# A change to a kernel

A Trainium2 kernel in raw Bass. Each change is traced through the code before it is run; then its result is given, and at the end why.

## The inputs

From the reference program:

~~~python
D_MODEL = 1024
BATCH = 1
SEQ = 256
DEPTH = 2
HEAD_DIM = 64
N_HEADS = D_MODEL // HEAD_DIM
D_FF = 4 * D_MODEL
DECAY_LORA = 64
AAA_LORA = 64
GATE_LORA = 160
N_SHIFT_MIX = 6
BLOCK_Q = 128
N_A_LAYERS = DEPTH // 2
N_B_LAYERS = DEPTH - N_A_LAYERS
NORM_EPS = 1e-6
GN_EPS = 64e-5
N_MIXERS = 2
NEG = -1e30
D_FF_2 = 4 * D_MODEL
RET_HEADS = 4
RET_DK = D_MODEL // RET_HEADS
RET_DV = 2 * RET_DK
RET_CHUNK = 128
RET_THETA = 10000.0
RET_IN = 2 * RET_HEADS * RET_DK + 2 * RET_HEADS * RET_DV
MOBA_HEADS = 8
MOBA_DH = D_MODEL // MOBA_HEADS
MOBA_BLOCK = 256
MOBA_TOPK = 3
MOBA_QCHUNK = 8
ROPE_THETA = 500000.0
ROPE_DIM = MOBA_DH // 4
MOBA_IN = 3 * MOBA_HEADS * MOBA_DH
_drawn_inputs = setup_inputs
def setup_inputs(seed=0):
    out = dict(first_inputs(seed))
    for name, value in second_inputs(seed + 1).items():
        if name != "x":
            out[name + "_2"] = value
    return out
def setup_inputs(seed=0):
    import zlib
    import numpy as np
    out = dict(_drawn_inputs(seed))
    spreads = {}
    factors = {'rwkv_w1': 8.0,
     'rwkv_w2': 8.0,
     'rwkv_a0': 2.977,
     'rwkv_a1': 3.052,
     'rwkv_a2': 3.171,
     'rwkv_k_k': 4.025,
     'rwkv_lnx_w': 2.787,
     'rwkv_lnx_b': 5.155,
     'kv_norm_g': 2.99,
     'k_norm_g': 5.84,
     'attn_norm_g': 5.918,
     'q_norm_g': 6.089,
     'ln_mlp_post_1_2': 2.787,
     'ln_mix_post_1_2': 2.904}
    for name, (base, spread) in spreads.items():
        noise = np.random.default_rng([zlib.crc32(name.encode()), seed]).standard_normal(out[name].shape)
        drawn = base * np.exp(spread * noise) if base else spread * noise
        out[name] = __import__('jax').numpy.asarray(drawn.astype(out[name].dtype))
    for name, factor in factors.items():
        out[name] = (out[name] * factor).astype(out[name].dtype)
    return out
~~~

## The kernel

This version passes the check below. Parts that the changes do not touch are left out, as marked.

~~~python
from contextlib import ExitStack
import numpy as np
import concourse.bass as bass
from concourse import mybir
F32 = mybir.dt.float32
F32R = mybir.dt.float32r
ACT = mybir.ActivationFunctionType
ALU = mybir.AluOpType
AXX = mybir.AxisListType.X
P = 128
D = 1024
T = 256
FF = 4096
MT = T // P
KT = D // P
RAW_RING, SPLIT_RING = 4, 2
UK, UN = 4, 512
NH = 16
HD = 64
LORA, GATE = 64, 160
RET_H, RET_DV = 4, 512
# ... lines 22 to 50 left out
U0, CHUNK0, READ_COUNT, UNITS = plan()
# ... lines 52 to 55 left out
TURNS = [("rwkv", "rwkv_norm_g", 8, True, 0), ("rwo", None, 8, False, 0), ("mlp0", "mlp_norm_g0", 8, True, 0),
# ... lines 57 to 61 left out
def turn_counts():
    turned, split, normed, b, s, n = [], [], [], 0, 0, 0
    for name, _, kt, norm, _ in TURNS:
# ... lines 65 to 67 left out
        b += kt // 2 if name != "attn" else 0
        s += kt // 2 if name != "rwkv" else 0
        n += 1 if norm else 0
    return turned, split, normed
TURNED0, SPLIT0, NORM0 = turn_counts()
RESIDUALS = {"rwkv": 0, "mlp0": 4, "kv": 8, "mlp1": 12, "ret": 16, "mlp2": 20, "moba": 24, "mlp3": 28}
ROOTS = {"rwkv": 0, "kv": 1, "ret": 2, "moba": 3}
FEEDS = ("mlp0", "kv", "attn", "mlp1", "ret", "mlp2", "moba", "mlp3")
def turn_bank(name, b):
    return (6, 7, 4, 5)[b] if name in FEEDS else 4 + b % 4
def constants():
    f = np.float32
    i = np.arange(P)
# ... lines 81 to 98 stand in the diff
    h = np.arange(RET_H, dtype=f)
    lg = np.log(1.0 - 2.0 ** (-5.0 - h.astype(np.float64)))
    t = np.arange(T)
# ... lines 102 to 109 left out
    c["rope_cos"] = np.concatenate([np.cos(a2), np.cos(a2)], 0).astype(f)
    c["rope_sin"] = np.concatenate([-np.sin(a2), np.sin(a2)], 0).astype(f)
    perm = np.zeros((P, ROPE), f)
    j = np.arange(ROPE)
# ... lines 114 to 120 stand in the diff
            return ctx.enter_context(nc.sbuf_tensor(name, shape, dt))
        def sem(name):
            return ctx.enter_context(nc.semaphore(name))
        X = sb("X", [P, MT, D])
        raw = sb("raw", [P, RAW_RING, UK, UN])
# ... lines 126 to 130 left out
        keep = {n: sb(f"c_{n}", list(a[n].shape)) for n in CONST_KEEP if n != "causal"}
        ident = keep["ident"]
# ... lines 133 to 138 left out
        psum = [ctx.enter_context(nc.psum_tensor(f"bank{i}", [P, 512], F32)) for i in range(8)]
        def at(off, *dims):
            n = int(np.prod(dims))
            assert off + n <= NA, (off, dims)
            v = arena[:, off:off + n]
            names = "abcd"[:len(dims)]
            if len(dims) == 1:
                return v
            return v.rearrange(f"p ({' '.join(names)}) -> p {' '.join(names)}", **dict(zip(names, dims)))
        def gain(name, k):
            i = VECS.index(name)
            return vecs[:, i, k:k + 1]
# ... lines 151 to 160 left out
        state_scale = small[:, 64:72]
# ... lines 162 to 170 left out
        rT, kT, V, G = at(14592, KT, T), at(16640, KT, T), at(18688, MT, D), at(20736, MT, D)
        tw, ta, sga, sgb = at(22784, T), at(23040, T), at(23296, T), at(23552, T)
        k16 = kT.rearrange("p k (c t) -> p (k c) t", c=2)
        sT, aT, lwT = at(0, KT, T), at(2080, KT, T), at(4128, KT, T)
        LW = P + 1
        Lx = at(6176, KT * 2, LW)
        E1, E2 = at(8240, KT * 2, LW), at(0, KT * 2, LW)
        kkT, sqT, rn = at(10496, KT, T), at(12544, KT, T), at(22784, T)
# ... lines 179 to 190 stand in the diff
        LNROW = raw[:, 3].rearrange("p (i k) n -> p i (k n)", i=2)
        ones, mids = at(24064, P), small[:, 104:120].unsqueeze(2)
# ... lines 193 to 215 left out
        hi_done, lo_done, unit_used = sem("hi_done"), sem("lo_done"), sem("unit_used")
        acc_read = {"act": sem("acc_read_act"), "dve": sem("acc_read_dve")}
# ... lines 218 to 225 left out
        turned, turned_hi, turned_lo, hT_ready = sem("turned"), sem("turned_hi"), sem("turned_lo"), sem("hT_ready")
        residual, eps_ready = sem("residual"), sem("eps_ready")
        row_ready, half_done = sem("row_ready"), sem("half_done")
        pss_done, pms_done, psd_done, ptmp_done = (sem(n) for n in (
            "pss_done", "pms_done", "psd_done", "ptmp_done"))
        up_done, up_low, up_sum, square_done, h_hi, h_lo = (sem(n) for n in (
            "up_done", "up_low", "up_sum", "square_done", "h_hi", "h_lo"))
        dve_step, pool_step = sem("dve_step"), sem("pool_step")
        first_mixed, first_hi, first_lo, mixed, mix_hi, mix_lo, lora1, lora1_act, lora2, lora2_read = (sem(n) for n in (
            "first_mixed", "first_hi", "first_lo", "mixed", "mix_hi", "mix_lo", "lora1", "lora1_act", "lora2", "lora2_read"))
        lw_ready, centred, exps_ready, sq_ready, sums_ready, sums_ms, sums_sd, rn_ready, rn_spread, spread_read = (
            sem(n) for n in ("lw_ready", "centred", "exps_ready", "sq_ready", "sums_ready", "sums_ms", "sums_sd",
# ... lines 238 to 251 stand in the diff
            "f_prod", "f_z", "f_abs", "f_ln", "negc_ready", "zeroed", "bias_in"))
        logits, masked, maxed, expd, e_turned, pt_ready, av_prod, att_out = (sem(n) for n in (
            "logits", "masked", "maxed", "expd", "e_turned", "pt_ready", "av_prod", "att_out"))
        rope_swapped, rope_cos, roped = sem("rope_swapped"), sem("rope_cos"), sem("roped")
        rotated, scores, decayed, ret_prod, ret_ss, ret_ms, ret_sd, ret_out = (sem(n) for n in (
# ... lines 257 to 261 left out
        def _(sp):
# ... lines 263 to 300 left out
        def _(act):
# ... lines 302 to 307 left out
            def hi_upto(n):
                while done[0] < min(n, UNITS):
                    hi_unit(done[0])
                    done[0] += 1
# ... lines 312 to 334 left out
            def turn_hi(name, banks=None):
                i = TI[name]
                _, g, kt, _, half = TURNS[i]
                for b in banks or range(kt // 2):
# ... lines 339 to 341 left out
                    src = bank_kt(turn_bank(name, b))
# ... lines 343 to 364 left out
            def by_token(dst, func=ACT.Copy):
                return lambda n, j, b: act.activation(dst[:, j, n * UN:(n + 1) * UN], b[:, :], func,
                                                      scale=norm_rstd[:, j:j + 1])
# ... lines 368 to 491 left out
            act.activation(E1, Lx, ACT.Exp).then_inc(exps_ready, 1)
            act.activation(E2, Lx, ACT.Exp, scale=-1.0).then_inc(exps_ready, 1)
            act.activation(state_scale, state_scale, ACT.Exp).then_inc(scale_ready, 1)
            act.wait_ge(prepared, 1)
            head_squares(0, kkT)
            read_chunk("v", 1, by_token_plain(V))
            for b in range(4):
                act.wait_ge(lora2, 8 + b + 1)
                act.activation(G[:, b // 2, (b % 2) * UN:(b % 2 + 1) * UN], psum[4 + b][:, :], ACT.Copy)\
                    .then_inc(lora2_read, 1)
# ... lines 502 to 507 stand in the diff
                act.wait_ge(y_centred, r + 1)
# ... lines 509 to 542 stand in the diff
            hi_upto(U0["rwo"] + 4 + 1)
            turn_hi("mlp0", (0, 1))
            hi_upto(U0["rwo"] + 4 + 2)
            turn_hi("mlp0", (2, 3))
# ... lines 547 to 643 left out
        def _(dve):
            done = [0]
            steps = [0]
            def step(ins):
                steps[0] += 1
                ins.then_inc(dve_step, 1)
                dve.wait_ge(dve_step, steps[0])
# ... lines 651 to 782 left out
            def att_norm(a0, g, dh, O):
# ... lines 784 to 789 left out
                src = psum[6 + g % 2][:, :].rearrange("p (h m d) -> p m h d", h=per, m=MT)
# ... lines 791 to 888 left out
            dve.scalar_tensor_tensor(kT, sqT, 1.0, kT, ALU.add, ALU.mult).then_inc(prepared, 1)
            lo_upto(11)
            for b in range(4):
# ... lines 892 to 894 left out
                ins.then_inc(spread_read, 1)
            dve.wait_ge(spread_read, 4)
            lo_upto(12)
            dve.wait_ge(exps_ready, 2)
            kk16 = kkT.rearrange("p k (c t) -> p (k c) t", c=2)
            r16 = rT.rearrange("p k (c t) -> p (k c) t", c=2)
# ... lines 901 to 920 stand in the diff
                if part == 0:
                    dve.wait_ge(y_ready, 2 * r + 2)
                    step(dve.tensor_reduce(gn_mean, y, AXX, ALU.add))
                    step(dve.tensor_scalar(gn_mean, gn_mean, 1.0 / HD, None, ALU.mult))
                elif part == 1:
                    dve.tensor_tensor(y, y, gn_mean.unsqueeze(2).broadcast_to((P, 8, HD)), ALU.subtract)\
                        .then_inc(y_centred, 1)
                elif part == 2:
                    dve.wait_ge(y_squared, r + 1)
                    step(dve.tensor_reduce(gn_var, YQ.rearrange("p (h d) -> p h d", h=8), AXX, ALU.add))
                    dve.tensor_scalar(gn_var, gn_var, 1.0 / HD, GN_EPS, ALU.mult, ALU.add).then_inc(gn_ms, 1)
                elif part == 3:
                    dve.wait_ge(gn_sd, r + 1)
                    step(dve.reciprocal(gn_var, gn_var))
                    step(dve.tensor_tensor(y, y, gn_var.unsqueeze(2).broadcast_to((P, 8, HD)), ALU.mult))
                elif part == 4:
                    dve.wait_ge(gate_ready, r + 1)
                    step(dve.tensor_tensor(y2, y2, G[:, r // 2, (r % 2) * UN:(r % 2 + 1) * UN], ALU.mult))
# ... lines 939 to 997 stand in the diff
            for part in range(3, 6):
                group_norm(3, part)
            turn_lo("rwo", (2, 3))
# ... lines 1001 to 1059 left out
            for i, (name, dst) in enumerate((("rq", rQ), ("rk", rK))):
                for n in range(2):
# ... lines 1062 to 1065 left out
                    for j in range(2):
                        h, s = 2 * n + j, j
                        src = bank_kt((g % 2) * 2 + j)
# ... lines 1069 to 1160 left out
        def _(pool):
            pool.wait_ge(const_in, 16 * (len(CONST_KEEP) - 2))
            pool.wait_ge(lora2, 12)
            pool.dma_start(SPREAD.rearrange("p k f -> p (k f)"), a["head_spread"]).then_inc(spread_in, 16)
# ... lines 1165 to 1170 stand in the diff
                v3 = v.rearrange("p (h d) -> p h d", h=8)
                bs = bonus[:, c * NH + (r % 2) * 8:c * NH + (r % 2) * 8 + 8]
                pool.wait_ge(y_prod, 2 * r + 2)
                if c == 0:
                    pool.wait_ge(state_prod, 2 * r + 2)
                pool.tensor_tensor(v3, v3, bs.unsqueeze(2).broadcast_to((P, 8, HD)), ALU.mult).then_inc(pool_step, 1)
                pool.wait_ge(pool_step, n + 1)
                pool.tensor_tensor(v, v, LNROW[:, 1, cols], ALU.add).then_inc(pool_step, 1)
                pool.wait_ge(pool_step, n + 2)
# ... lines 1180 to 1192 stand in the diff
            pool.wait_ge(h_lo, 4 * MLP_STEPS)
            pool.dma_start(wf.rearrange("p k n -> p (k n)"), a["wf"]).then_inc(fox_in, 16)
            pool.dma_start(fbias[0:NH, :], a["f_bias"]).then_inc(fox_in, 16)
            pool.dma_start(fCAUSAL, a["causal"]).then_inc(fox_in, 16)
            pool.dma_start(SPREAD.rearrange("p k f -> p (k f)"), a["head_spread"]).then_inc(spread_in, 16)
            pool.memset(fKP, 0.0).then_inc(zeroed, 1)
            pool.wait_ge(spread_read, 12)
# ... lines 1200 to 1219 left out
        def _(pe):
# ... lines 1221 to 1261 left out
            def chunk(name, n, form, half=0, kts=KT, ready=None, mid=None, by_rows=False):
# ... lines 1263 to 1307 left out
            def mlp(i, after):
                b, name, t0 = U0[f"mlp{i}"], f"mlp{i}", 4 * MLP_STEPS * i
                def up(u, j, kg):
                    pe.wait_ge(lo_done, u + 1)
                    for f in range(UK):
                        t = 4 * j + f
                        bank = psum[up_bank(t)]
# ... lines 1315 to 1461 left out
            pe.wait_ge(const_in, 16 * (len(CONST_KEEP) - 2))
            head_sums(0, KKSQ)
# ... lines 1464 to 1509 stand in the diff
                            ins = pe.matmul(psum[7][:, 16 * cq + 2 * p:16 * cq + 2 * p + 2],
# ... lines 1511 to 1579 stand in the diff
            turn("rwo", Y, (0, 1))
# ... lines 1581 to 1590 left out
            chunk("fq", 0, "feature", 1, ready=lambda b: pe.wait_ge(turned_lo, SPLIT0[TI["fo"]]))
# ... lines 1592 to 1696 left out
def laid_out(i):
# ... lines 1698 to 1707 left out
    rows = {"lnx_w": f["rwkv_lnx_w"][0], "lnx_b": f["rwkv_lnx_b"][0]}
# ... lines 1709 to 1715 left out
    cols = np.arange(D).reshape(RET_H, P, 2).transpose(0, 2, 1).reshape(-1)
    ret, mo = f["w_in_0_2"], f["w_in_1_2"]
# ... lines 1718 to 1739 left out
~~~

## The check

Each version is built for the chip and then run in the instruction-level simulator with its race detector on. The run must end, and the outputs must be finite and agree with the reference within bounds. A version can fail by a data race, a semaphore race, a deadlock, NaN or inf, wrong values, a read of memory that it has not written, or a refusal by the build. The simulator fills memory that was never written with NaN and refuses most reads of bytes that still belong to an earlier tile.

## Change 1, to the kernel above

~~~diff
--- before.py
+++ after.py
@@ -81,18 +81,18 @@
     c = {"ident": np.eye(P, dtype=f)}
     strict = (i[:, None] < i[None, :]).astype(f)
     incl = (i[:, None] <= i[None, :]).astype(f)
-    c["pair_masks"] = np.concatenate([strict, incl, strict, incl], 1)
+    c["pair_masks"] = np.concatenate([strict, incl, incl], 1)
+    j = np.arange(HD)
     lm = []
-    for m in (1, 2, 4, 8, 16, 32, 64):
-        b = i // m
+    for m in (1, 2, 4, 8, 16, 32):
+        b = j // m
         lm.append(((b[:, None] % 2 == 1) & (b[None, :] == b[:, None] - 1)).astype(f))
-    c["first_mask"] = -lm[0].T
-    c["level_masks"] = np.concatenate(lm[1:], 1)
+    half = [strict[0:HD, 0:HD], -lm[0].T, -lm[0], np.eye(HD, dtype=f)] + lm[1:]
+    c["scan_masks"] = np.tile(np.concatenate(half, 1), (2, 1))
     c["head_window"] = np.zeros((P, 142), f)
     c["head_window"][i, 14 + i // HD] = 1.0
     c["head_spread"] = (i[:, None] == np.arange(D)[None, :] // HD).astype(f)
     c["head_blocks"] = (i[:, None] // HD == i[None, :] // HD).astype(f)
-    c["head_halves"] = np.stack([(i // HD == 0), (i // HD == 1)], 1).astype(f)
     c["ones_row"] = np.ones((1, KT * T), f)
     causal = np.where(i[:, None] >= i[None, :], 0.0, NEG).astype(f)
     c["causal"] = np.concatenate([causal, np.zeros((P, P), f), causal], 1)
@@ -114,7 +114,7 @@
     perm[(j + ROPE // 2) % ROPE, j] = 1.0
     c["rope_swap"] = perm
     return c
-CONST_KEEP = ["ident", "pair_masks", "first_mask", "level_masks", "head_window", "head_blocks", "head_halves", "causal"]
+CONST_KEEP = ["ident", "pair_masks", "scan_masks", "head_window", "head_blocks", "causal"]
 def build(nc, a, out):
     with ExitStack() as ctx:
         def sb(name, shape, dt=F32):
@@ -179,12 +179,14 @@
         AR = at(4128, KT * 2, 2, P)
         BE = aT
         Y = at(0, MT, D)
-        M = [at(8240 + 2048 * l, 4, 512) for l in range(2)]
-        TI_ = [at(12336 + 512 * l, 4, P) for l in range(2)]
-        TT_ = [at(13360 + 512 * l, 4, P) for l in range(2)]
-        PM = [at(14384 + 512 * l, 4, P) for l in range(2)]
+        MB, X2, TI_, TT_ = (at(10496 + 1024 * i, 2, KT, HD) for i in range(4))
+        PM = [at(1024, 2, KT, HD), at(8240, 2, KT, HD)]
+        M2 = [at(14592, 4, 3, P), raw[:, 2].rearrange("p k n -> p (k n)")[:, UN:4 * UN].rearrange(
+            "p (h b t) -> p h b t", h=4, b=3)]
+        KB = at(9264, 4, P)
         KKSQ = at(14592, KT, T)
         SA = [at(22784 + 256 * l, 256) for l in range(2)]
+        SR = [at(16128 + 256 * l, 256) for l in range(2)]
         S0 = at(23296, KT, P)
         BONUS = raw[:, 2].rearrange("p k (a t) -> p (k a) t", a=2)
         YQ = raw[:, 2, 0]
@@ -238,14 +240,17 @@
                              "rn_ready", "rn_spread", "spread_read"))
         bonus_prod, bonus_sum, bonus_read, prepared, rho_ready, scale_ready = (sem(n) for n in (
             "bonus_prod", "bonus_sum", "bonus_read", "prepared", "rho_ready", "scale_ready"))
-        pair_prod, pair_masked, first_ready, first_turned, inv_ready, half_prod, half_masked, step_prod, \
-            rhs_prod, rhs_ready, sa_prod, sa_ready, y_prod, y_ready, keys_turned, keys_ready, state_prod, \
+        pair_prod, pair_masked, half_prod, half_masked, inv_prod, inv_doubled, step_prod, doubled = (sem(n) for n in (
+            "pair_prod", "pair_masked", "half_prod", "half_masked", "inv_prod", "inv_doubled", "step_prod", "doubled"))
+        beta_prod, beta_ready, turn_prod, ti_ready, tt_half, tt_ready, corner_prod, corner_ready, p1_prod, p1_ready, \
+            t12_prod, t12_ready, t22_ready = (sem(n) for n in (
+                "beta_prod", "beta_ready", "turn_prod", "ti_ready", "tt_half", "tt_ready", "corner_prod",
+                "corner_ready", "p1_prod", "p1_ready", "t12_prod", "t12_ready", "t22_ready"))
+        rhs_prod, rhs_ready, sa_prod, sa_ready, y_prod, y_ready, keys_turned, keys_ready, state_prod, \
             state_ready = (sem(n) for n in (
-                "pair_prod", "pair_masked", "first_ready", "first_turned", "inv_ready", "half_prod",
-                "half_masked", "step_prod", "rhs_prod", "rhs_ready", "sa_prod", "sa_ready", "y_prod", "y_ready",
+                "rhs_prod", "rhs_ready", "sa_prod", "sa_ready", "y_prod", "y_ready",
                 "keys_turned", "keys_ready", "state_prod", "state_ready"))
         kappa_ready, cleared = sem("kappa_ready"), sem("cleared")
-        doubled, inv_prod, inv_doubled = sem("doubled"), sem("inv_prod"), sem("inv_doubled")
         y_centred, y_squared, gn_ms, gn_sd, y_done, gate_ready = (sem(n) for n in (
             "y_centred", "y_squared", "gn_ms", "gn_sd", "y_done", "gate_ready"))
         f_prod, f_z, f_abs, f_ln, negc_ready, zeroed, bias_in = (sem(n) for n in (
@@ -502,6 +507,13 @@
             hi_upto(U0["r"] + 2)
             head_roots(0)
             read_chunk("r", 0, by_feature(rT))
+            hi_upto(U0["r"] + 4)
+            def corner(c):
+                for f in range(2):
+                    act.wait_ge(corner_prod, 2 * c + f + 1)
+                    act.activation(X2[0:HD, f], psum[f][0:HD, :].rearrange("p (h s) -> p h s", h=KT), ACT.Copy)\
+                        .then_inc(corner_ready, 1)
+            corner(0)
             read_chunk("r", 1, by_feature(rT))
             hi_upto(U0["rwo"] + 2)
             def group_norm(r):
@@ -509,34 +521,37 @@
                 act.activation(YQ, Y[:, r // 2, (r % 2) * UN:(r % 2 + 1) * UN], ACT.Square).then_inc(y_squared, 1)
                 act.wait_ge(gn_ms, r + 1)
                 act.activation(gn_var, gn_var, ACT.Sqrt).then_inc(gn_sd, 1)
-            for r in range(4):
-                c = r // 2
-                for l in range(2):
-                    gi = 2 * r + l
-                    act.wait_ge(first_turned, gi + 1)
-                    act.activation(TI_[l], psum[2 + l][:, :].rearrange("p (h s) -> p h s", h=4), ACT.Copy)\
-                        .then_inc(inv_ready, 1)
-                if r >= 1:
-                    group_norm(r - 1)
-                if r == 0:
+            for c in range(2):
+                if c == 0:
                     act.wait_ge(bonus_sum, 1)
                     act.activation(bonus, psum[7][:, 0:32], ACT.Copy).then_inc(bonus_read, 1)
-                for l in range(2):
-                    act.wait_ge(rhs_prod, 2 * r + l + 1)
-                    act.activation(SA[l], psum[6 + l][:, 0:256], ACT.Copy, scale=-1.0).then_inc(rhs_ready, 1)
-                for l in range(2):
-                    act.wait_ge(sa_prod, 2 * r + l + 1)
-                    act.activation(SA[l], psum[6 + l][:, 0:256], ACT.Copy).then_inc(sa_ready, 1)
-                for l in range(2):
-                    q = (2 * r + l) % 4
-                    act.wait_ge(y_prod, 2 * r + l + 1)
-                    act.activation(Y[:, c, q * 256:(q + 1) * 256], psum[6 + l][:, 0:256], ACT.Copy)\
-                        .then_inc(y_ready, 1)
-                if c == 0:
-                    for l in range(2):
-                        act.wait_ge(keys_turned, 2 * r + l + 1)
-                        act.activation(PM[l], psum[l][:, :].rearrange("p (h s) -> p h s", h=4), ACT.Copy)\
+                else:
+                    corner(1)
+                    group_norm(0)
+                    group_norm(1)
+                for f in range(2):
+                    act.wait_ge(p1_prod, 2 * c + f + 1)
+                    act.activation(X2[HD:P, f], psum[f][HD:P, :].rearrange("p (h s) -> p h s", h=KT), ACT.Copy)\
+                        .then_inc(p1_ready, 1)
+                for f in range(2):
+                    act.wait_ge(t12_prod, 2 * c + f + 1)
+                    act.activation(PM[c][HD:P, f], TT_[HD:P, f], ACT.Copy).then_inc(t22_ready, 1)
+                    act.activation(PM[c][0:HD, f], psum[2 + f][0:HD, :].rearrange("p (h s) -> p h s", h=KT),
+                                   ACT.Copy, scale=-1.0).then_inc(t12_ready, 1)
+                for g in range(4):
+                    G_ = 4 * c + g
+                    act.wait_ge(rhs_prod, G_ + 1)
+                    act.activation(SR[g % 2], psum[4][:, 0:256], ACT.Copy, scale=-1.0).then_inc(rhs_ready, 1)
+                    if c == 0:
+                        act.wait_ge(keys_turned, g + 1)
+                        act.activation(KB, psum[6][:, :].rearrange("p (h s) -> p h s", h=4), ACT.Copy)\
                             .then_inc(keys_ready, 1)
+                    act.wait_ge(sa_prod, G_ + 1)
+                    act.activation(SA[g % 2], psum[4][:, 256:512], ACT.Copy).then_inc(sa_ready, 1)
+                    if c and g == 3:
+                        group_norm(2)
+                    act.wait_ge(y_prod, G_ + 1)
+                    act.activation(Y[:, c, g * 256:(g + 1) * 256], psum[5][:, 0:256], ACT.Copy).then_inc(y_ready, 1)
             turn_hi("rwo", (0, 1))
             group_norm(3)
             turn_hi("rwo", (2, 3))
@@ -901,20 +916,53 @@
             b16 = BE.rearrange("p k (c t) -> p (k c) t", c=2)
             step(dve.tensor_tensor(aT, kkT, aT, ALU.mult))
             dve.tensor_tensor(b16, b16, E2[:, :, 1:LW], ALU.mult).then_inc(prepared, 1)
-            dve.tensor_tensor(AR[:, :, 0], kk16, E1[:, :, 0:P], ALU.mult)
-            for n in range(2):
-                dve.wait_ge(acc_read["act"], READ_COUNT[CHUNK0["r"] + n][1])
-                q = slice(n * KT, (n + 1) * KT)
-                dve.tensor_tensor(AR[:, q, 1], r16[:, q], E1[:, q, 1:LW], ALU.mult).then_inc(rho_ready, 1)
-            dve.wait_ge(rho_ready, 2)
-            for blk in range(4):
-                ins = dve.memset(M[0][HD:P, :, blk * P:blk * P + HD], 0.0)
-            step(ins)
+            dve.tensor_tensor(AR[:, :, 0], kk16, E1[:, :, 0:P], ALU.mult).then_inc(prepared, 1)
             dve.wait_ge(scale_ready, 1)
             dve.wait_ge(const_in, 16 * (len(CONST_KEEP) - 2))
-            first4 = keep["first_mask"][:, :].unsqueeze(1).broadcast_to((P, 4, P))
-            ident4 = ident[:, :].unsqueeze(1).broadcast_to((P, 4, P))
-            pm = keep["pair_masks"]
+            masks = keep["scan_masks"][:, :].rearrange("p (i s) -> p i s", s=HD)
+            pm = keep["pair_masks"][:, :].rearrange("p (b t) -> p b t", b=3)
+            def eight(i):
+                return masks[:, i:i + 1].broadcast_to((P, KT, HD))
+            def bank8(b):
+                return psum[b][:, :].rearrange("p (h s) -> p h s", h=KT)
+            def prepare(c):
+                for f in range(2):
+                    dve.wait_ge(beta_prod, 2 * c + f + 1)
+                    dve.tensor_tensor(MB[:, f], bank8(4 + f), eight(0), ALU.mult).then_inc(beta_ready, 1)
+                for f in range(2):
+                    dve.wait_ge(turn_prod, 2 * c + f + 1)
+                    step(dve.tensor_tensor(TI_[:, f], bank8(6 + f), eight(2), ALU.mult))
+                    dve.tensor_tensor(TI_[:, f], TI_[:, f], eight(3), ALU.add).then_inc(ti_ready, 1)
+            def level(c, i, work):
+                for f in range(2):
+                    n = 10 * c + 2 * i + f
+                    dve.wait_ge(half_prod, n + 1)
+                    dve.tensor_tensor(PM[c][:, f], bank8(f), eight(4 + i), ALU.mult).then_inc(half_masked, 1)
+                work(i)
+                for f in range(2):
+                    n = 10 * c + 2 * i + f
+                    dve.wait_ge(inv_prod, n + 1)
+                    dve.tensor_tensor(TI_[:, f], TI_[:, f], bank8(2 + f), ALU.subtract).then_inc(inv_doubled, 1)
+                    dve.wait_ge(step_prod, n + 1)
+                    dve.tensor_tensor(TT_[:, f], TT_[:, f], bank8(4 + f), ALU.subtract).then_inc(doubled, 1)
+            def pair_mask(c, g):
+                G_ = 4 * c + g
+                if G_ >= 2:
+                    dve.wait_ge(y_prod, G_ - 1)
+                if c == 0 and g < 2:
+                    dve.wait_ge(cleared, g + 1)
+                for h in range(4):
+                    dve.wait_ge(pair_prod, 4 * G_ + h + 1)
+                    b = psum[h][:, 0:3 * P].rearrange("p (b t) -> p b t", b=3)
+                    for rows, ts in ((slice(0, HD), slice(0, HD)), (slice(0, P), slice(HD, P))):
+                        ins = dve.tensor_tensor(M2[g % 2][rows, h, :, ts], b[rows, :, ts], pm[rows, :, ts], ALU.mult)
+                    ins.then_inc(pair_masked, 1)
+            def state(g):
+                dve.wait_ge(state_prod, g + 1)
+                for pp in range(2):
+                    p = 2 * g + pp
+                    dve.scalar_tensor_tensor(S0[:, p], psum[7][:, pp * P:(pp + 1) * P], state_scale[:, p:p + 1],
+                                             keep["head_blocks"][:, :], ALU.mult, ALU.mult).then_inc(state_ready, 1)
             def group_norm(r, part):
                 y2 = Y[:, r // 2, (r % 2) * UN:(r % 2 + 1) * UN]
                 y = y2.rearrange("p (h d) -> p h d", h=8)
@@ -939,59 +987,41 @@
                 else:
                     dve.tensor_tensor(y2, y2, V[:, r // 2, (r % 2) * UN:(r % 2 + 1) * UN], ALU.add)\
                         .then_inc(y_done, 1)
-            for r in range(4):
-                c = r // 2
-                for l in range(2):
-                    gi = 2 * r + l
-                    if gi == 1:
-                        dve.wait_ge(cleared, 4)
-                    for h in range(4):
-                        b = psum[4 * l + h]
-                        dve.wait_ge(pair_prod, 4 * gi + h + 1)
-                        for rows, ts in ((slice(0, HD), slice(0, HD)), (slice(0, P), slice(HD, P))):
-                            m4, b4, k4 = (x[rows].rearrange("p (b t) -> p b t", b=4)[:, :, ts]
-                                          for x in (M[l][:, h], b[:, :], pm[:, :]))
-                            ins = dve.tensor_tensor(m4, b4, k4, ALU.mult)
-                        ins.then_inc(pair_masked, 1)
-                    dve.wait_ge(pair_masked, 4 * gi + 4)
-                    step(dve.tensor_tensor(TT_[l], M[l][:, :, 0:P], first4, ALU.mult))
-                    dve.tensor_tensor(TT_[l], TT_[l], ident4, ALU.add).then_inc(first_ready, 1)
-                if r == 0:
+            def first_work(i):
+                if i < 2:
+                    dve.wait_ge(acc_read["act"], READ_COUNT[CHUNK0["r"] + i][1])
+                    q = slice(i * KT, (i + 1) * KT)
+                    dve.tensor_tensor(AR[:, q, 1], r16[:, q], E1[:, q, 1:LW], ALU.mult).then_inc(rho_ready, 1)
+                elif i == 2:
+                    dve.wait_ge(rho_ready, 2)
+                    dve.wait_ge(kappa_ready, 1)
+                    dve.wait_ge(lo_done, U0["rwo"])
+                    for p in range(KT):
+                        ins = dve.scalar_tensor_tensor(BONUS[:, p].rearrange("p (c t) -> p c t", c=2),
+                                                       AR[:, 2 * p:2 * p + 2, 1], gain("r_k", p),
+                                                       k16[:, 2 * p:2 * p + 2], ALU.mult, ALU.mult)
+                    ins.then_inc(bonus_prod, 1)
+                elif i == 3:
                     lo_upto(U0["rwo"] + 2)
-                for i in range(6):
-                    lm = keep["level_masks"][:, i * P:(i + 1) * P].unsqueeze(1).broadcast_to((P, 4, P))
-                    for l in range(2):
-                        n = 12 * r + 2 * i + l
-                        dve.wait_ge(half_prod, n + 1)
-                        dve.tensor_tensor(PM[l], psum[l][:, :].rearrange("p (h s) -> p h s", h=4), lm, ALU.mult)\
-                            .then_inc(half_masked, 1)
-                    if r >= 1:
-                        group_norm(r - 1, i)
-                    elif i == 0:
-                        dve.wait_ge(kappa_ready, 1)
-                        dve.wait_ge(lo_done, U0["rwo"])
-                        for p in range(KT):
-                            ins = dve.scalar_tensor_tensor(BONUS[:, p].rearrange("p (c t) -> p c t", c=2),
-                                                           AR[:, 2 * p:2 * p + 2, 1], gain("r_k", p),
-                                                           k16[:, 2 * p:2 * p + 2], ALU.mult, ALU.mult)
-                        ins.then_inc(bonus_prod, 1)
-                    for l in range(2):
-                        n = 12 * r + 2 * i + l
-                        if i < 5:
-                            dve.wait_ge(inv_prod, 10 * r + 2 * i + l + 1)
-                            dve.tensor_tensor(TI_[l], TI_[l], psum[2 + l][:, :].rearrange("p (h s) -> p h s", h=4),
-                                              ALU.subtract).then_inc(inv_doubled, 1)
-                        dve.wait_ge(step_prod, n + 1)
-                        dve.tensor_tensor(TT_[l], TT_[l], psum[4 + l][:, :].rearrange("p (h s) -> p h s", h=4),
-                                          ALU.subtract).then_inc(doubled, 1)
+            def norm_work(i):
+                for r, part in ([(0, 0), (0, 1)], [(0, 2), (0, 3), (0, 4)], [(0, 5), (1, 0), (1, 1)],
+                                [(1, 2), (1, 3)], [(1, 4), (1, 5)])[i]:
+                    group_norm(r, part)
+            prepare(0)
+            dve.wait_ge(kappa_ready, 1)
+            for c in range(2):
+                if c:
+                    prepare(1)
+                for i in range(5):
+                    level(c, i, norm_work if c else first_work)
+                for g in range(4):
+                    pair_mask(c, g)
+                    if c == 0 and g:
+                        state(g - 1)
                 if c == 0:
-                    for l in range(2):
-                        p0 = 2 * (2 * r + l)
-                        dve.wait_ge(state_prod, 2 * r + l + 1)
-                        for pp in range(2):
-                            dve.scalar_tensor_tensor(S0[:, p0 + pp], psum[2 + l][:, pp * P:(pp + 1) * P],
-                                                     state_scale[:, p0 + pp:p0 + pp + 1], keep["head_blocks"][:, :],
-                                                     ALU.mult, ALU.mult).then_inc(state_ready, 1)
+                    state(3)
+            for part in range(6):
+                group_norm(2, part)
             for part in range(3):
                 group_norm(3, part)
             turn_lo("rwo", (0, 1))
@@ -1165,6 +1195,15 @@
             pool.wait_ge(prepared, 2)
             pool.wait_ge(exps_ready, 2)
             pool.tensor_tensor(k16, k16, E2[:, :, 1:LW], ALU.mult).then_inc(kappa_ready, 1)
+            def first_turn(c):
+                masks = keep["scan_masks"][:, :].rearrange("p (i s) -> p i s", s=HD)
+                for f in range(2):
+                    pool.wait_ge(beta_ready, 2 * c + f + 1)
+                    pool.tensor_tensor(TT_[:, f], MB[:, f], masks[:, 1:2].broadcast_to((P, KT, HD)), ALU.mult)\
+                        .then_inc(tt_half, 1)
+                    pool.wait_ge(tt_half, 2 * c + f + 1)
+                    pool.tensor_tensor(TT_[:, f], TT_[:, f], masks[:, 3:4].broadcast_to((P, KT, HD)), ALU.add)\
+                        .then_inc(tt_ready, 1)
             def gate(r):
                 c, cols, n = r // 2, slice((r % 2) * UN, (r % 2 + 1) * UN), 3 * r
                 v, gt = V[:, c, cols], G[:, c, cols]
@@ -1180,13 +1219,15 @@
                 pool.tensor_tensor(v, v, gt, ALU.mult).then_inc(pool_step, 1)
                 pool.wait_ge(pool_step, n + 3)
                 pool.tensor_tensor(gt, gt, LNROW[:, 0, cols], ALU.mult).then_inc(gate_ready, 1)
+            first_turn(0)
             pool.wait_ge(rho_ready, 2)
-            for blk in range(4):
-                pool.memset(M[1][:, :, blk * P:blk * P + HD], 0.0).then_inc(cleared, 1)
+            pool.memset(M2[0][HD:P, :, :, 0:HD].rearrange("p h b t -> p (h b) t"), 0.0).then_inc(cleared, 1)
             pool.wait_ge(lo_done, U0["rwo"])
             for i in range(2):
                 pool.dma_start(LNROW[:, i], a[ROWS[i]].partition_broadcast(P)).then_inc(lnrow_in, 16)
             pool.wait_ge(bonus_read, 1)
+            pool.memset(M2[1][HD:P, :, :, 0:HD].rearrange("p h b t -> p (h b) t"), 0.0).then_inc(cleared, 1)
+            first_turn(1)
             pool.wait_ge(lnrow_in, 32)
             for r in range(4):
                 gate(r)
@@ -1464,46 +1505,82 @@
             chunk("r", 0, "feature", 0, ready=lambda b: pe.wait_ge(mix_lo, 2))
             pe.wait_ge(lora2_read, 12)
             head_spread(0, rn)
-            chunk("r", 1, "feature", 0)
-            pe.wait_ge(spread_read, 4)
-            pe.wait_ge(prepared, 3)
-            pe.wait_ge(kappa_ready, 1)
-            pe.wait_ge(rho_ready, 1)
-            for r in range(4):
-                c = r // 2
-                if r:
-                    pe.wait_ge(rho_ready, 2)
-                    pe.wait_ge(y_ready, 2 * r)
-                    pe.wait_ge(state_ready, 4 * min(r, 2))
-                for l in range(2):
-                    gi = 2 * r + l
-                    p0 = 2 * (gi % 4)
-                    for pp in range(2):
-                        if gi == 0 and pp == 1:
-                            pe.wait_ge(acc_read["act"], READ_COUNT[CHUNK0["r"] + 1][1])
-                        for s, src in enumerate((BE, kT)):
-                            for f in range(2):
-                                half = slice(f * HD, (f + 1) * HD)
-                                ins = pe.matmul(psum[4 * l + 2 * pp + f][:, s * T:(s + 1) * T],
-                                                src[half, p0 + pp, c * P:(c + 1) * P], AR[half, (p0 + pp) * 2 + c],
-                                                start=(s == 0), stop=(s == 1))
-                                if s:
-                                    ins.then_inc(pair_prod, 1)
-                for i in range(6):
-                    for l in range(2):
+            def half_tiles(c, f, blk):
+                rows, ts = slice(f * HD, (f + 1) * HD), slice(c * P + blk * HD, c * P + (blk + 1) * HD)
+                return rows, ts, slice(blk * HD, (blk + 1) * HD)
+            def prepare(c):
+                if c == 0:
+                    pe.wait_ge(spread_read, 4)
+                    pe.wait_ge(prepared, 4)
+                    pe.wait_ge(acc_read["act"], READ_COUNT[CHUNK0["r"]][1])
+                else:
+                    pe.wait_ge(sa_ready, 4)
+                    pe.wait_ge(y_ready, 4)
+                    pe.wait_ge(keys_ready, 4)
+                    pe.wait_ge(state_ready, 8)
+                    pe.wait_ge(pair_masked, 16)
+                for turned_ in range(2):
+                    for p in range(KT):
+                        for f, blk in ((0, 0), (1, 1), (0, 1), (1, 0)):
+                            rows, ts, cols = half_tiles(c, f, blk)
+                            o = psum[4 + 2 * turned_ + f][cols, p * HD:(p + 1) * HD]
+                            be, kap = BE[rows, p, ts], AR[rows, 2 * p + c, 0, cols]
+                            ins = pe.matmul(o, kap if turned_ else be, be if turned_ else kap, start=(p == 0),
+                                            stop=(p == KT - 1))
+                            if p == KT - 1 and (f, blk) in ((0, 1), (1, 0)):
+                                ins.then_inc(turn_prod if turned_ else beta_prod, 1)
+                for p in range(KT):
+                    for f in range(2):
+                        rows, ts, _ = half_tiles(c, f, 0)
+                        ins = pe.matmul(psum[f][0:HD, p * HD:(p + 1) * HD], BE[rows, p, ts], AR[rows, 2 * p + c, 0, HD:P],
+                                        start=(p == 0), stop=(p == KT - 1))
+                        if p == KT - 1:
+                            ins.then_inc(corner_prod, 1)
+            chunk("r", 1, "feature", 0, mid=(4, lambda: prepare(0)))
+            def both(bank, w, x, f):
+                for p in range(KT):
+                    for blk in range(2):
+                        rows = slice(blk * HD, (blk + 1) * HD)
+                        ins = pe.matmul(psum[bank][rows, p * HD:(p + 1) * HD], w[rows, f, p], x[rows, f, p],
+                                        start=(p == 0), stop=(p == KT - 1))
+                return ins
+            def pair_products(c, g):
+                G_ = 4 * c + g
+                if g:
+                    pe.wait_ge(pair_masked, 4 * G_)
+                for pp in range(2):
+                    p = 2 * g + pp
+                    for s, src in enumerate((kT, BE)):
+                        for f in range(2):
+                            rows = slice(f * HD, (f + 1) * HD)
+                            b = psum[2 * pp + f]
+                            w = src[rows, p, c * P:(c + 1) * P]
+                            if s == 0:
+                                pe.matmul(b[:, 0:2 * P], w, AR[rows, 2 * p + c], start=True, stop=False)
+                            else:
+                                pe.matmul(b[:, 2 * P:3 * P], w, AR[rows, 2 * p + c, 1], start=False, stop=True)\
+                                    .then_inc(pair_prod, 1)
+            def carried(c, g, bank, which):
+                for pp in range(2):
+                    p = 2 * g + pp
+                    pe.matmul(psum[bank][:, pp * P:(pp + 1) * P], AR[:, 2 * p + c, which], S0[:, p],
+                              start=(pp == 0), stop=False)
+            for c in range(2):
+                if c:
+                    prepare(1)
+                for i in range(5):
+                    for f in range(2):
+                        n = 10 * c + 2 * i + f
                         if i == 0:
-                            pe.wait_ge(first_ready, 2 * r + l + 1)
-                            for h in range(4):
-                                ins = pe.transpose(psum[2 + l][:, h * P:(h + 1) * P], TT_[l][:, h], ident[:, :])
-                            ins.then_inc(first_turned, 1)
-                            pe.wait_ge(inv_ready, 2 * r + l + 1)
+                            pe.wait_ge(ti_ready, 2 * c + f + 1)
+                            pe.wait_ge(tt_ready, 2 * c + f + 1)
+                            pe.wait_ge(corner_ready, 2 * c + f + 1)
+                            if c == 0 and f == 0:
+                                pe.wait_ge(acc_read["act"], READ_COUNT[CHUNK0["r"] + 1][1])
                         else:
-                            pe.wait_ge(inv_doubled, 10 * r + 2 * (i - 1) + l + 1)
-                        for h in range(4):
-                            ins = pe.matmul(psum[l][:, h * P:(h + 1) * P], M[l][:, h, 0:P], TI_[l][:, h],
-                                            start=(h == 0), stop=(h == 3))
-                        ins.then_inc(half_prod, 1)
-                    if r == 0 and i == 2:
+                            pe.wait_ge(inv_doubled, n - 1)
+                        both(f, MB, TI_, f).then_inc(half_prod, 1)
+                    if c == 0 and i == 4:
                         pe.wait_ge(bonus_prod, 1)
                         for q in range(2 * KT):
                             cq, p = q // KT, q % KT
@@ -1511,69 +1588,87 @@
                                             BONUS[:, p, cq * P:(cq + 1) * P], keep["head_window"][:, 14:16],
                                             start=(q == 0), stop=(q == 2 * KT - 1))
                         ins.then_inc(bonus_sum, 1)
-                    for l in range(2):
-                        pe.wait_ge(half_masked, 12 * r + 2 * i + l + 1)
+                    for f in range(2):
+                        n = 10 * c + 2 * i + f
+                        pe.wait_ge(half_masked, n + 1)
                         if i:
-                            pe.wait_ge(doubled, 12 * r + 2 * (i - 1) + l + 1)
-                        if i < 5:
-                            for h in range(4):
-                                ins = pe.matmul(psum[2 + l][:, h * P:(h + 1) * P], TT_[l][:, h], PM[l][:, h],
-                                                start=(h == 0), stop=(h == 3))
-                            ins.then_inc(inv_prod, 1)
-                        for h in range(4):
-                            ins = pe.matmul(psum[4 + l][:, h * P:(h + 1) * P], PM[l][:, h], TT_[l][:, h],
-                                            start=(h == 0), stop=(h == 3))
-                        ins.then_inc(step_prod, 1)
-                def carried(l, p0, which):
-                    for pp in range(2):
-                        pe.matmul(psum[6 + l][:, pp * P:(pp + 1) * P], AR[:, (p0 + pp) * 2 + c, which],
-                                  S0[:, p0 + pp], start=(pp == 0), stop=False)
-                if r == 0:
+                            pe.wait_ge(doubled, n - 1)
+                        both(2 + f, TT_, PM[c], f).then_inc(inv_prod, 1)
+                        both(4 + f, PM[c], TT_, f).then_inc(step_prod, 1)
+                for f in range(2):
+                    pe.wait_ge(inv_doubled, 10 * c + 8 + f + 1)
+                    for p in range(KT):
+                        ins = pe.matmul(psum[f][HD:P, p * HD:(p + 1) * HD], X2[0:HD, f, p], TI_[0:HD, f, p],
+                                        start=(p == 0), stop=(p == KT - 1))
+                    ins.then_inc(p1_prod, 1)
+                for f in range(2):
+                    pe.wait_ge(doubled, 10 * c + 8 + f + 1)
+                    pe.wait_ge(p1_ready, 2 * c + f + 1)
+                    for p in range(KT):
+                        ins = pe.matmul(psum[2 + f][0:HD, p * HD:(p + 1) * HD], X2[HD:P, f, p], TT_[HD:P, f, p],
+                                        start=(p == 0), stop=(p == KT - 1))
+                    ins.then_inc(t12_prod, 1)
+                pe.wait_ge(t12_ready, 2 * c + 2)
+                pe.wait_ge(t22_ready, 2 * c + 2)
+                if c == 0:
+                    pe.wait_ge(kappa_ready, 1)
+                    pe.wait_ge(rho_ready, 2)
                     pe.wait_ge(bonus_read, 1)
-                for l in range(2):
-                    p0 = 2 * ((2 * r + l) % 4)
+                pair_products(c, 0)
+                for g in range(4):
+                    G_ = 4 * c + g
+                    pe.wait_ge(pair_masked, 4 * G_ + 4)
+                    if G_:
+                        pe.wait_ge(sa_ready, G_)
                     if c:
-                        carried(l, p0, 0)
+                        pe.wait_ge(state_ready, 2 * g + 2)
+                        carried(c, g, 4, 0)
                     for h in range(4):
-                        hd = (2 * p0 + h) * HD
-                        ins = pe.matmul(psum[6 + l][:, h * HD:(h + 1) * HD], M[l][:, h, 2 * P:3 * P],
-                                        V[:, c, hd:hd + HD], start=(c == 0 and h == 0), stop=(h == 3))
+                        hd = (4 * g + h) * HD
+                        ins = pe.matmul(psum[4][:, h * HD:(h + 1) * HD], M2[g % 2][:, h, 0], V[:, c, hd:hd + HD],
+                                        start=(c == 0 and h == 0), stop=(h == 3))
                     ins.then_inc(rhs_prod, 1)
-                for l in range(2):
-                    pe.wait_ge(rhs_ready, 2 * r + l + 1)
-                    pe.wait_ge(doubled, 12 * r + 10 + l + 1)
-                    for h in range(4):
-                        ins = pe.matmul(psum[6 + l][:, h * HD:(h + 1) * HD], TT_[l][:, h],
-                                        SA[l][:, h * HD:(h + 1) * HD], start=(h == 0), stop=(h == 3))
-                    ins.then_inc(sa_prod, 1)
-                for l in range(2):
-                    p0 = 2 * ((2 * r + l) % 4)
-                    pe.wait_ge(sa_ready, 2 * r + l + 1)
-                    if c:
-                        carried(l, p0, 1)
-                    for h in range(4):
-                        hd = (2 * p0 + h) * HD
-                        o = psum[6 + l][:, h * HD:(h + 1) * HD]
-                        pe.matmul(o, M[l][:, h, P:2 * P], SA[l][:, h * HD:(h + 1) * HD], start=(c == 0 and h == 0),
-                                  stop=False)
-                        ins = pe.matmul(o, M[l][:, h, 3 * P:4 * P], V[:, c, hd:hd + HD], start=False,
-                                        stop=(h == 3))
-                    ins.then_inc(y_prod, 1)
-                if c == 0:
-                    for l in range(2):
-                        p0 = 2 * (2 * r + l)
+                    if g < 3:
+                        pair_products(c, g + 1)
+                    if c == 0:
+                        if g:
+                            pe.wait_ge(keys_ready, g)
                         for s, src in enumerate((BE, kT)):
                             for pp in range(2):
                                 k = (2 * s + pp) * P
-                                ins = pe.transpose(psum[l][:, k:k + P], src[:, p0 + pp, 0:P], ident[:, :])
+                                ins = pe.transpose(psum[6][:, k:k + P], src[:, 2 * g + pp, 0:P], ident[:, :])
                         ins.then_inc(keys_turned, 1)
-                    for l in range(2):
-                        p0 = 2 * (2 * r + l)
-                        pe.wait_ge(keys_ready, 2 * r + l + 1)
+                    pe.wait_ge(rhs_ready, G_ + 1)
+                    for h in range(4):
+                        p, f = 2 * g + h // 2, h % 2
+                        pe.matmul(psum[4][0:HD, 256 + h * HD:256 + (h + 1) * HD], TT_[0:HD, f, p],
+                                  SR[g % 2][0:HD, h * HD:(h + 1) * HD], start=(h == 0), stop=(h == 3))
+                    for h in range(4):
+                        p, f = 2 * g + h // 2, h % 2
+                        ins = pe.matmul(psum[4][HD:P, 256 + h * HD:256 + (h + 1) * HD], PM[c][:, f, p],
+                                        SR[g % 2][:, h * HD:(h + 1) * HD], start=(h == 0), stop=(h == 3))
+                    ins.then_inc(sa_prod, 1)
+                    if G_:
+                        pe.wait_ge(y_ready, G_)
+                    if c:
+                        carried(c, g, 5, 1)
+                    for h in range(4):
+                        hd = (4 * g + h) * HD
+                        pe.matmul(psum[5][:, h * HD:(h + 1) * HD], M2[g % 2][:, h, 1], V[:, c, hd:hd + HD],
+                                  start=(c == 0 and h == 0), stop=False)
+                    pe.wait_ge(sa_ready, G_ + 1)
+                    for h in range(4):
+                        ins = pe.matmul(psum[5][:, h * HD:(h + 1) * HD], M2[g % 2][:, h, 2],
+                                        SA[g % 2][:, h * HD:(h + 1) * HD], start=False, stop=(h == 3))
+                    ins.then_inc(y_prod, 1)
+                    if c == 0:
+                        pe.wait_ge(keys_ready, g + 1)
+                        if g:
+                            pe.wait_ge(state_ready, 2 * g)
                         for pp in range(2):
-                            o = psum[2 + l][:, pp * P:(pp + 1) * P]
-                            pe.matmul(o, PM[l][:, pp], SA[l][:, pp * P:(pp + 1) * P], start=(pp == 0), stop=False)
-                            ins = pe.matmul(o, PM[l][:, 2 + pp], V[:, 0, (p0 + pp) * P:(p0 + pp + 1) * P],
+                            o = psum[7][:, pp * P:(pp + 1) * P]
+                            pe.matmul(o, KB[:, pp], SA[g % 2][:, pp * P:(pp + 1) * P], start=(pp == 0), stop=False)
+                            ins = pe.matmul(o, KB[:, 2 + pp], V[:, 0, (2 * g + pp) * P:(2 * g + pp + 1) * P],
                                             start=False, stop=(pp == 1))
                         ins.then_inc(state_prod, 1)
             pe.wait_ge(y_done, 3)
~~~

### Trace

1. Hunks in diff order.
- Constants: `pair_masks` goes to three blocks (384 columns); `scan_masks` (9×64 = 576 columns) replaces `first_mask` and `level_masks`; `head_halves` goes.
- `CONST_KEEP`: eight names become six.
- Arena: `MB, X2, TI_, TT_`, `PM`, `M2`, `KB`, `SR` placed.
- Semaphores: 13 added, three removed.
- Scalar engine: `hi_upto(U0["r"] + 4)`, `corner`, a per-chunk loop over four groups.
- Vector engine: `prepare`, `level`, `pair_mask`, `state`, work slots.
- GpSimd: `first_turn`, two memsets.
- PE: `prepare` inside `chunk("r", 1)`, 64-wide inverse, group loop on banks 0-7.

2. Constants. The list is strict, -lm0.T, -lm0, eye, then five levels m=2..32, so `eight(4 + i)` for i=0..4 hits indices 4..8 of 9. `np.tile` gives 128 rows. Const waits become 16·4; five tensors remain besides `causal`, and the old count was also one below that number (6 of 7). The load loop is left out. The constant area shrinks. No printed line still uses a removed constant.

3. Arena in floats. MB 10496-11520 and X2 11520-12544 lie on kkT; TI_ 12544-13568 and TT_ 13568-14592 on sqT. PM[0] 1024-2048 lies on E2 and Y[:,1]; PM[1] 8240-9264 and KB 9264-9776 on E1; M2[0] 14592-16128 and SR 16128-16640 on rT. M2[1] is raw slot 2, 512-2048, clear of YQ at 0-512. Does kkT outlive MB? Its last printed reader is `dve.tensor_tensor(AR[:, :, 0], kk16, ...)`, now the fourth `prepared`; PE waits `prepared, 4` before `beta_prod`, and MB and X2 follow PE results. Closed.

4. E2 under PM[0]: GpSimd reads E2 until `kappa_ready`. Vector runs `prepare(0)` (MB, TI_ only), then `dve.wait_ge(kappa_ready, 1)`, then levels. Closed. Y[:,1] is written only in c=1, after PE's last PM[0] read (the `sa_prod` of group 3). rT and E1 end with `rho_ready` 2, which GpSimd awaits before M2[0]'s memset; PE awaits it before the groups, hence before SR and KB. BONUS under M2[1]: the memset follows `bonus_read`. Closed.

5. Can the mid-chunk `prepare(0)` deadlock? It needs `prepared` 4; Vector gets there after `lo_upto(12)`, which needs unit 11 split high. If r occupies units 8-11 (consistent with 12 as the last value before rwo), Scalar does `hi_upto(U0["r"] + 4)` before `corner(0)`. Slots for 10 and 11 in a ring of two free when 8 and 9, chunk r0, are used. Nothing there needs r1 finished. `corner(0)` then gets `corner_prod` from the mid call, and `read_chunk("r", 1)` follows. The body of `chunk` and its `mid` are left out.

6. Banks at that time. The removed code waited for r1's reading before banks 2 and 3, and for `rho_ready` 1 (r0 read) before 0 and 1. So r1 accumulates in 2,3. `prepare(0)` uses 4-7, freed by `spread_read` 4 and `lora2_read` 12, and 0-1, after r0's read count. Level 0 waits r1's count before touching 2,3. Closed.

7. PSUM bits. In `prepare`, each (f, blk) starts at p=0 and clears only its two quadrants; later p find clear bits and overwrite. Order (0,0),(1,1),(0,1),(1,0) makes (0,1) the last for f=0 and (1,0) for f=1, where `beta_prod` rises. `pair_products` starts 0:256, then 256:384 lands on cleared bits. In bank 4, sa's starts clear bits only, after `rhs_ready`. c=1 seeds with `carried` start at pp=0, then adds. All agree.

8. Row tiles: do two of them collide? `prepare` ties f to bank, so row tiles go to separate banks. `both` alternates rows 0-63 and 64-127 in one bank, but writes partitions 0-63 and 64-127. The Trainium skill's PSUM page quotes the vendor that different row tiles may not access one bank at once, while its measurement has the collision per bank and quadrant. The quadrants here are disjoint. By the measured rule it is clean; by the vendor's sentence it stays a risk.

9. Level counts. n = 10c+2i+f. `inv_doubled, n - 1` equals 10c+2(i-1)+f+1: the previous level's count. First: n=0 uses `ti_ready`, `tt_ready`, `corner_ready`. Middle, c=0,i=2,f=1: n=5, waits 4 = levels 0 and 1 complete except level 1 f=1? Increments through level 1 f=1 number 4, so it is complete. Last, c=1,i=4,f=1: n=19, waits 18. `doubled, n - 1` matches. PM is rewritten only after the `half_prod` that PE issues behind the previous level's reads.

10. Mathematics. TT is the inverse of upper I+U, with 12 block -TT11·U12·TT22. `X2[0:HD]` = U12; p1 = U12ᵀ·TI11 = (TT11·U12)ᵀ; its transpose times TT22, scaled -1, fills PM[0:HD]. `PM[c][HD:P]` copies TT22 after `t12_prod`, each f behind its own `doubled` wait. Rows 0-63 of sa use TT11 alone, rows 64-127 use PM with K=128. Right. M2 blocks: 0 = κ strict with V, 1 = κ incl with V, 2 = β incl with SA; masks match.

11. Group loop. `pair_mask` G=2 waits `y_prod` 1, G=7 waits 6: slot freed by G-2. `pair_products` waits `pair_masked` 4G; c=1,g=0 is covered by `pair_masked, 16` in `prepare(1)`. Bank 4: `rhs_ready`, `sa_ready`; bank 5: `y_ready` G; bank 6: `keys_ready`; bank 7: `bonus_read`, then `state_ready` 2g. State(0) comes after `pair_mask(0,1)`, whose products PE issued inside g=0, and `cleared` 2 needs only `bonus_read`. No cycle. KB is overwritten after `keys_turned` g+1, behind PE's state products of g-1.

12. GpSimd now runs `first_turn(1)` before `gate(0)`. It needs `beta_ready` 3,4 from c=1's prepare, which needs no gate. Gates are first needed at `norm_work(1)` part 4, after levels begin. TT_ reuse: Scalar's `t22_ready` goes through PE and Vector to `beta_ready`. In-place add is held by `tt_half`. Its operands are SBUF only, as GpSimd requires.

13. Norms. Scalar in c=1 does `corner(1)`, then norms 0 and 1, while PE needs it again only at p1; Vector supplies `gn_ms` 2 at work slot 3. Norm 2 on Scalar at g=3 waits `y_centred` 3; Vector reaches it after `pair_mask(1,3)`, whose `y_prod` 6 is already due, and `y_ready` 6 comes from g=1. PE's y of group 7 needs `y_ready` 7, given at g=2. Totals of `y_ready`, `state_ready`, `sa_ready` stay 8, 8, 8 for later waits. DMA reload of raw slots 2,3 is gated in left-out lines; M2[1]'s last read precedes norm 3's YQ use, which that slot already had to outlast.

14. Weighing. No fault found. The riskiest accesses are the PM[0] writes over E2, closed by `dve.wait_ge(kappa_ready, 1)`, and the diagonal row tiles of `both` in one bank, closed by disjoint quadrants under the measured rule. Residual doubt is the unseen `mid` and loader lines. The forecast is that the version passes.

Verdict before the run: it passes the check (chance of passing: 80 in 100).

### Result

The version failed with a data race.

~~~text
PsumBankConflict: PSUM bank conflict (core 0): PE WRITE(bank5) and the earlier Activation READ(bank5) both use PSUM bank 5, partitions 0-31, and nothing orders them: the earlier instruction is Activation instruction #128 and engine PE is only synchronized with Activation instructions through #127.
Prior Instruction I-740 : ACT Activation wait:S[y_prod]>=8 out=[dt.float32@arena_set+1792:[[24320, 128], [1, 256]]] in=[dt.float32@bank5_set:[[512, 128], [1, 256]], 0, 1, 0] func=ActivationFunctionType.Copy  update:S[y_ready]++1
Current Instruction I-7274 :  PE Matmult out=[dt.float32@bank5_set:[[512, 128], [1, 128]]] in=[dt.float32@c_ident_set:[[128, 128], [1, 128]], dt.float32@arena_set+256:[[24320, 128], [1, 128]]] start_tensor_calc=True stop_tensor_calc=True is_transpose=True tile_size=(128, 128) tile_position=(0, 0) 
~~~

## Trying a fix

The message sets a PE transpose writing bank 5 against Activation's earlier bank 5 read, the copy waiting for `y_prod` 8 and raising `y_ready`. That copy is group 7's `act.activation(Y[:, c, g * 256:(g + 1) * 256], psum[5][:, 0:256], ACT.Copy)`. The change moved y from banks 6 and 7 to bank 5. `turn("rwo", Y, (0, 1))` writes banks 4 and 5, as `turn_bank` gives `4 + b % 4`. Its `y_done` 3 ends norm 2, which needs only `y_ready` 6, and PE's last loop wait is `y_ready` 7. A repair can hold PE until `y_ready` 8. Placing the wait before the turn keeps the new bank layout. Bank 4 is covered by `sa_ready` 8, bank 6 by `keys_ready` 4, bank 7 by `state_ready` 8 and `ti_ready` 4, so no further printed place needs it.

~~~diff
--- before.py
+++ after.py
@@ -1673,4 +1673,5 @@
                         ins.then_inc(state_prod, 1)
             pe.wait_ge(y_done, 3)
+            pe.wait_ge(y_ready, 8)
             turn("rwo", Y, (0, 1))
             def rwo_ready(b):
~~~

The scalar engine raises `y_ready` eight times, and the eighth follows the reported read, so PE's transposes into bank 5 come after it. That copy needs `y_prod` 8, already issued by PE, and norm 2, whose waits need nothing from the turn, so no cycle arises. No count or space changes. What remains is a later fault that this one hid, chiefly in left-out loader or turn lines over `M2[1]` and raw slot 2. Chance of passing: 82 in 100.

The patched version passed the check.

The run confirms that the patched version passes; it was not run on a chip. The patch cures the fault by ordering PE behind the eighth read, and keeps the change. It gives up any overlap of that copy with the transposes into bank 4, which need no such wait. The cause's "PE's last loop wait is `y_ready` 7" is false: `pe.wait_ge(sa_ready, G_ + 1)`, at 8, follows it. Its "bank 6 by `keys_ready` 4" is not enough: Vector reads bank 6 last, in `prepare(1)`, and `ti_ready` 3 covers that read.

## Why change 1 failed

The deciding rule is that two engines must be ordered on one bank and quadrant, whatever addresses they touch there. It comes from the message and the Trainium skill's PSUM page, which makes overlap a collision on a chip; whether timing would overlap there is not run. Before the change, y used `psum[6 + l]`, so the first two transposed blocks, in banks 4 and 5, missed its readers.

The trace in hindsight. Step 11 closed bank 5 with "bank 5: `y_ready` G", which covers only the previous group's read and says nothing after the last group. Step 13 then wrote that the `y_ready` total stays 8 "for later waits" without naming a later PE wait for 8. The printed lines show none before the first turn.

No step visited `turn("rwo", Y, (0, 1))` with `turn_bank`, although both are printed. Evaluating b=1 and following the turn's wait back to the `y_ready` count it stands for would have exposed the gap.

The row-tile risk in step 8 is also in the patched version, where the simulator raised nothing; that settles nothing about the chip.

To carry over. When a change moves a result to another PSUM bank, find the next instruction that touches the same bank and quadrant after the loop's last trip. If the final access before it is by another engine, check that it is ordered behind that access rather than the one before it.
